# A change to a kernel

A Trainium2 kernel in raw Bass. Each change is traced through the code before it is run; then its result is given, and at the end why.

## The inputs

From the reference program:

~~~python
D_MODEL = 1024
BATCH = 1
SEQ = 256
DEPTH = 2
HEAD_DIM = 64
ROPE_THETA = 10000.0
NORM_EPS = 1e-6
Q_BLOCK = 128
NEG_INF = -1e30
NSA_Q_HEADS = 8
NSA_KV_HEADS = 2
NSA_GROUP = NSA_Q_HEADS // NSA_KV_HEADS
N_BRANCH = 3
CMP_LEN = 32
CMP_STRIDE = 16
CMP_HIDDEN = 256
SLC_LEN = 64
SLC_TOPN = 16
WIN_LEN = 512
FORCE_BONUS = 1e4
DIL_PAIRS = ((128, 1), (512, 4), (2048, 16))
DIL_N_GROUPS = len(DIL_PAIRS)
DIL_HEADS_PER_GROUP = 4
DIL_SLOT_HEADS = DIL_N_GROUPS * DIL_HEADS_PER_GROUP
DIL_MAX_WINDOW = max(w for w, _ in DIL_PAIRS)
SB_HEADS = D_MODEL // HEAD_DIM
D_FF = 2816
CONV_WIDTH = 3
NSA_Q_COLS = NSA_Q_HEADS * HEAD_DIM
NSA_KV_COLS = 2 * N_BRANCH * NSA_KV_HEADS * HEAD_DIM
NSA_GATE_COLS = NSA_Q_HEADS * N_BRANCH
DIL_COLS = 3 * DIL_SLOT_HEADS * HEAD_DIM
EVEN_IN = NSA_Q_COLS + NSA_KV_COLS + NSA_GATE_COLS + DIL_COLS
EVEN_OUT = NSA_Q_HEADS * HEAD_DIM + DIL_HEADS_PER_GROUP * HEAD_DIM
ODD_IN = 3 * SB_HEADS * HEAD_DIM
ODD_OUT = SB_HEADS * HEAD_DIM
def setup_inputs(seed: int = 0) -> dict:
    key = jax.random.key(seed)
    ks = jax.random.split(key, 13)
    n_even = (DEPTH + 1) // 2
    n_odd = DEPTH // 2
    f32 = jnp.float32
    def w(k, shape, fan_in):
        return jax.random.normal(k, shape, f32) * fan_in ** -0.5
    return {
        'x': jax.random.normal(ks[0], (BATCH, SEQ, D_MODEL), f32),
        'norm_g': 1.0 + 0.05 * jax.random.normal(ks[1], (DEPTH, 4, D_MODEL), f32),
        'even_w_in': w(ks[2], (n_even, D_MODEL, EVEN_IN), D_MODEL),
        'even_w_out': w(ks[3], (n_even, EVEN_OUT, D_MODEL), EVEN_OUT),
        'cmp_pe': 0.02 * jax.random.normal(ks[4], (n_even, 2, CMP_LEN, HEAD_DIM), f32),
        'cmp_w1': w(ks[5], (n_even, 2, CMP_LEN * HEAD_DIM, CMP_HIDDEN), CMP_LEN * HEAD_DIM),
        'cmp_w2': w(ks[6], (n_even, 2, CMP_HIDDEN, HEAD_DIM), CMP_HIDDEN),
        'odd_w_in': w(ks[7], (n_odd, D_MODEL, ODD_IN), D_MODEL),
        'odd_w_out': w(ks[8], (n_odd, ODD_OUT, D_MODEL), ODD_OUT),
        'ffn_w_up': w(ks[9], (DEPTH, D_MODEL, 2 * D_FF), D_MODEL),
        'ffn_conv_w': w(ks[10], (DEPTH, CONV_WIDTH, 2 * D_FF), CONV_WIDTH),
        'ffn_conv_b': 0.02 * jax.random.normal(ks[11], (DEPTH, 2 * D_FF), f32),
        'ffn_w_down': w(ks[12], (DEPTH, D_FF, D_MODEL), D_FF),
    }
def setup_inputs(seed=0):
    import zlib
    import numpy as np
    out = dict(_drawn_inputs(seed))
    spreads = {}
    factors = {}
    for name, (base, spread) in spreads.items():
        noise = np.random.default_rng([zlib.crc32(name.encode()), seed]).standard_normal(out[name].shape)
        drawn = base * np.exp(spread * noise) if base else spread * noise
        out[name] = jnp.asarray(drawn.astype(out[name].dtype))
    for name, factor in factors.items():
        out[name] = (out[name] * factor).astype(out[name].dtype)
    return out
~~~

## The kernel

This version passes the check below. Parts that the changes do not touch are left out, as marked.

~~~python
from contextlib import ExitStack
import numpy as np
import concourse.bass as bass
from concourse import mybir
F32 = mybir.dt.float32
F32R = mybir.dt.float32r
BF16 = mybir.dt.bfloat16
ALU = mybir.AluOpType
ACT = mybir.ActivationFunctionType
AX = mybir.AxisListType
P = 128
SEQ = 256
TT = SEQ // P
D = 1024
KT = D // P
HD = 64
EPS = 1e-6
NEG = -1e30
NSA_HEADS = 8
NSA_G = 2
NSA_PER = NSA_HEADS // NSA_G
BRANCH = 3
CMP_LEN = 32
CMP_STRIDE = 16
NC = (SEQ - CMP_LEN) // CMP_STRIDE + 1
CMP_H = 256
# ... lines 27 to 30 left out
SLOTS = 4
D_FF = 2816
FT = D_FF // P
TAPS = 3
SB_HEADS = 16
SCALE = HD ** -0.5
BLK = 512
UNIT = 4 * BLK
RING = 4
LOOK = 2
UP_CHUNKS = 2 * FT * P // BLK
EVEN_KT = (NSA_HEADS + SLOTS) * HD // P
STAGES = [("in0", 7 * 2 + 4), ("out0", 2 * EVEN_KT // 4), ("up0", UP_CHUNKS * 2), ("down0", 2 * FT // 4),
          ("in1", 6 * 2), ("out1", 2 * KT // 4), ("up1", UP_CHUNKS * 2), ("down1", 2 * FT // 4)]
FIRST_UNIT = {}
NUNITS = 0
for _name, _n in STAGES:
    FIRST_UNIT[_name] = NUNITS
# ... lines 49 to 54 stand in the diff
    with ctx:
        def sem(name):
            return ctx.enter_context(nc.semaphore(name))
        def sb(name, shape, dt=F32, c=ctx):
            return c.enter_context(nc.sbuf_tensor(name, shape, dt))
        h = sb("h", [P, TT, D])
        xn = sb("xn", [P, TT, D])
        xhi = sb("xhi", [P, KT, SEQ], F32R)
        xlo = sb("xlo", [P, KT, SEQ], F32R)
# ... lines 64 to 71 stand in the diff
        c_cmask = sb("c_cmask", [P, 2, TT, NC])
        c_mask = sb("c_mask", [P, NG + 1, SEQ], BF16)
        c_identf = sb("c_identf", [P, P])
        c_identb = sb("c_identb", [P, P], BF16)
        c_tri = sb("c_tri", [P, 2, P])
        c_wg = sb("c_wg", [P, KT, NSA_HEADS * BRANCH])
        wg_hi = sb("wg_hi", [P, KT, NSA_HEADS * BRANCH], F32R)
# ... lines 79 to 86 stand in the diff
        a = ctx.enter_context(ExitStack())
        vbuf = sb("vbuf", [P, TT, 1280], F32, a)
        qkT = sb("qkT", [P, 18, SEQ], F32, a)
# ... lines 90 to 98 left out
        mask_f = t12[:, 0, :, :].rearrange("p t (m c) -> p (t m) c", c=SEQ)
# ... lines 100 to 116 left out
        hid_hi = sb("hid_hi", [P, FT, SEQ], F32R, a)
        hid_lo = sb("hid_lo", [P, FT, SEQ], F32R, a)
        conv = sb("conv", [P, 2, 4, SEQ], F32, a)
        act_g = sb("act_g", [P, 2, 2, SEQ], F32, a)
        hidf = sb("hidf", [P, 2, 2, SEQ], F32, a)
# ... lines 122 to 138 stand in the diff
        x2_turned, x2_out, xb_pad, xb_sum, xb_hid, xb_split = (
            sem(s) for s in ("x2_turned", "x2_out", "xb_pad", "xb_sum", "xb_hid", "xb_split"))
        hid_gelu, hid_turned, hid_out = (sem(s) for s in ("hid_gelu", "hid_turned", "hid_out"))
        cmp_ready, kc_prod, kc_rot, vc_out, kc_turned, kc_out = (
            sem(s) for s in ("cmp_ready", "kc_prod", "kc_rot", "vc_out", "kc_turned", "kc_out"))
        cs_ready, cs_step, cs_exp, pc_turned, pc_out = (
            sem(s) for s in ("cs_ready", "cs_step", "cs_exp", "pc_turned", "pc_out"))
        it_scores, it_max, it_exp, it_coef, it_norm, it_turned, it_pT, it_pv, it_ohi, it_olo = (
            sem("it_" + s) for s in ("scores", "max", "exp", "coef", "norm", "turned", "pT", "pv", "ohi", "olo"))
        sb_z, sb_absd, sb_exp1, sb_ln, sb_spd, sb_cum, sb_prob, sb_pv, sb_ohi, sb_olo = (
            sem("sb_" + s) for s in ("z", "absd", "exp1", "ln", "spd", "cum", "prob", "pv", "ohi", "olo"))
        up_ident, up_tap1, up_free, up_gelu, up_hf, up_hi, up_lo = (
# ... lines 151 to 166 left out
        def ends(steps, first):
            u, found = first, {}
            for step in steps:
                if step[0] in ("unit", "cmp1"):
                    u += 1
                    if step[2] == 1:
# ... lines 173 to 180 stand in the diff
        @block.sync
        def _(sp):
            for t in range(TT):
                sp.dma_start(h[:, t, :], x[t * P:(t + 1) * P, :]).then_inc(x_in[t], 16)
            for u in range(RING):
                sp.dma_start(raw[:, u, :], weights[u]).then_inc(raw_in[u], 16)
            rounds = (NUNITS - RING) // RING
            with sp.Fori(0, rounds) as i:
                for s in range(RING):
                    sp.wait_ge(lo_done, RING * i + (s + 1))
                    sp.dma_start(raw[:, s, :], weights[bass.ds(RING * i + (RING + s), 1)]
                                 .rearrange("u p n -> (u p) n")).then_inc(raw_in[s], 16)
            for u in range(RING + rounds * RING, NUNITS):
# ... lines 194 to 214 stand in the diff
                    act.wait_ge(unit_used, at[0] - (RING - 1))
                act.copy(whi[:, slot, :], raw[:, slot, :]).then_inc(hi_done, 1)
            def split_ahead(u):
# ... lines 218 to 249 stand in the diff
                if step[0] in ("unit", "cmp1"):
                    split_ahead(u)
                    u += 1
                if step == ("unit", 0, 1):
                    act.wait_ge(unit_used, EVEN_END["unit", 0])
                    for t in range(TT):
                        src = ps[:, t, 0:4 * HD].rearrange("p (k d) -> p k d", d=HD).unsqueeze(2)
                        act.copy(xn[:, 0, t * BLK:(t + 1) * BLK].rearrange("p (k e d) -> p k e d", e=2, d=HD),
                                 src.to_broadcast([P, 4, 2, HD]))
                    act.copy(vbuf[:, :, V_SLC:BLK], ps[:, 0:2, V_SLC:BLK]).then_inc(in_free_act, 1)
                elif step == ("gate",):
                    act.wait_ge(gate_ready, 1)
                    act.activation(gates[:], ps[:, 7, 0:TT * 24].rearrange("p (t c) -> p t c", t=TT), ACT.Tanh,
                                   scale=0.5).then_inc(gate_tanh, 1)
# ... lines 264 to 291 left out
            def it_probs(n):
# ... lines 293 to 297 left out
                if kind == "dil":
                    act.activation(probs[:, s, 0:NG * w].rearrange("p (m c) -> p m c", c=w),
                                   psh[:, 4 * s:4 * s + NG, 0:w], ACT.Exp, bias=stat[:, s, 0:1],
                                   accum_out=stat[:, s, 4:5]).then_inc(it_exp, 1)
# ... lines 302 to 315 left out
            def it_hi(n):
                p0, p1, tile, tok = o_place(n)
                act.wait_ge(it_pv, n + 1)
                act.copy(xhi[p0:p1, tile, tok], ps[p0:p1, 6 + n % 2, 0:P]).then_inc(it_ohi, 1)
            it_probs(0)
            for n in range(NI + 1):
                if n + 1 < NI:
                    it_probs(n + 1)
                if n < NI:
                    it_pTout(n)
# ... lines 326 to 334 stand in the diff
                    act.wait_ge(unit_used, u0 + 2 + 2 * at)
                    for bank in range(2):
                        for m in (2 * bank, 2 * bank + 1):
                            act.activation(conv[:, par, m, :], psh[:, 4 * par + m, :], ACT.Identity,
                                           scale=c_conv[:, bass.ds(cofs + (4 * m + 2), 1)],
                                           bias=c_conv[:, bass.ds(cofs + (4 * m + 3), 1)]).then_inc(up_ident, 1)
                def gelu(par, at):
                    act.wait_ge(up_free, 1 + k0 + 1 + at)
                    act.activation(act_g[:, par], conv[:, par, 0:2, :], ACT.Gelu_apprx_tanh).then_inc(up_gelu, 1)
                def hidden_hi(par, at, tile):
                    act.wait_ge(up_hf, 1 + k0 + 1 + at)
# ... lines 346 to 349 left out
                with act.Fori(0, (UP_CHUNKS - 1) // 2) as i:
                    for j in range(2):
# ... lines 352 to 356 left out
                        if j == 0:
                            act.wait_ge(up_hf, 1 + k0 + 2 * i)
                        else:
                            act.wait_ge(up_hf, 1 + k0 + 2 * i + 1)
                        identities(par, 2 * i + (1 + j), (2 * i + (1 + j)) * 16 + layer * UP_CHUNKS * 16)
                        hidden_hi(1 - par, 2 * i + j, bass.ds(4 * i + 2 * j, 2))
                last = UP_CHUNKS - 1
# ... lines 364 to 370 stand in the diff
            for step in ODD_STEPS:
                if step[0] == "unit":
                    split_ahead(u)
                    u += 1
                    if step[2] == 1:
                        c = step[1]
                        act.wait_ge(unit_used, ODD_END["unit", c])
# ... lines 378 to 401 left out
            def sb_hi(n):
                act.wait_ge(sb_pv, n + 1)
                act.copy(xhi[:, n, :], ps[:, 6 + n % 2, 0:SEQ]).then_inc(sb_ohi, 1)
            sb_soft(0)
            for n in range(NP + 1):
                if n + 1 < NP:
                    sb_soft(n + 1)
                if n < NP:
                    sb_weights(n)
# ... lines 411 to 418 stand in the diff
                dve.wait_ge(hi_done, at + 1)
                dve.tensor_tensor(wlo[:, slot, :], raw[:, slot, :], whi[:, slot, :].bitcast(F32),
                                  ALU.subtract).then_inc(lo_done, 1)
            def split_ahead(u):
# ... lines 423 to 464 stand in the diff
                dve.wait_ge(unit_used, EVEN_END["unit", c])
                if c >= 2:
                    dve.wait_ge(staged, TT * (c - 1))
                parts = {1: [(0, 8, 0)], 2: [(0, 8, 0)], 3: [(0, 4, 0), (4, 8, 1)], 4: [(0, 8, 1)], 5: [(0, 4, 1)]}[c]
                for t in range(TT):
                    src = ps[:, bank + t, :].rearrange("p (h d) -> p h d", d=HD)
                    t1 = t12[:, 0, t, :].rearrange("p (h d) -> p h d", d=HD)
                    t2 = t12[:, 1, t, :].rearrange("p (h d) -> p h d", d=HD)
                    half = HD // 2
# ... lines 474 to 484 left out
            for step in EVEN_STEPS:
# ... lines 486 to 493 left out
                elif step == ("x2T",):
                    dve.wait_ge(x2_out, 2)
                    for kind in range(2):
                        for g in range(NSA_G):
                            v = x2[:, 2 * kind + g, :].rearrange("p (n k) -> p k n", k=8)
                            dst = xbf[:, kind, :].rearrange("p (k g n) -> p k g n", g=2, n=NC)
                            for kh in range(2):
                                ins = dve.tensor_tensor(
                                    dst[:, 8 * kh:8 * kh + 8, g, :], v[:, :, kh:kh + NC],
                                    c_pe2[:, kind, 8 * kh:8 * kh + 8].unsqueeze(2).to_broadcast([P, 8, NC]), ALU.add)
                            ins.then_inc(xb_sum, 1)
                    dve.wait_ge(xb_hid, 1)
                    dve.tensor_tensor(xb_lo[:, :, 0:CKT * 2 * NC], xbf[:],
                                      xb_hi[:, :, 0:CKT * 2 * NC].bitcast(F32), ALU.subtract).then_inc(xb_split, 1)
                elif step == ("hidT",):
# ... lines 509 to 514 stand in the diff
                    dve.tensor_tensor(kcr[:, 2, :], src, c_ropec[:, 0, :], ALU.mult)
                    dve.tensor_tensor(kcr[:, 3, 0:half], src[:, half:HD], c_ropec[:, 1, 0:half], ALU.mult)
                    dve.tensor_tensor(kcr[:, 3, half:HD], src[:, 0:half], c_ropec[:, 1, half:HD],
                                      ALU.mult).then_inc(kc_prod, 1)
                    dve.wait_ge(kc_prod, 1)
                    for k in range(2):
                        ins = dve.tensor_tensor(kcr[:, k, :], kcr[:, 2, :], kcr[:, 3, :], ALU.add)
# ... lines 522 to 598 left out
            def it_lo(n):
                kind, j, t = ITEMS[n]
                p0, p1, tile = (HD * (j % 2), HD * (j % 2) + HD, NSA_PER + j // 2) if kind == "dil" else (0, P, j)
                tok = slice(t * P, (t + 1) * P)
                dve.wait_ge(it_ohi, n + 1)
                dve.tensor_tensor(xlo[p0:p1, tile, tok], ps[p0:p1, 6 + n % 2, 0:P],
                                  xhi[p0:p1, tile, tok].bitcast(F32), ALU.subtract).then_inc(it_olo, 1)
# ... lines 606 to 612 left out
                    it_lo(n - 1)
            def plain_stage(name):
# ... lines 615 to 623 stand in the diff
                        dve.wait_ge(up_ident, 4 * (k0 + at) + 2 * (bank + 1))
                        for m in (2 * bank, 2 * bank + 1):
                            ins = dve.scalar_tensor_tensor(
                                conv[:, par, m, 1:SEQ], psh[:, 4 * par + m, 0:SEQ - 1],
                                c_conv[:, bass.ds(cofs + (4 * m + 1), 1)], conv[:, par, m, 1:SEQ], ALU.mult, ALU.add)
                        ins.then_inc(up_tap1, 1)
                    for bank in range(2):
                        dve.wait_ge(up_tap1, 2 * (k0 + at) + (bank + 1))
# ... lines 632 to 637 left out
                split_ahead(u0 + 1)
                taps(0, 0, layer * UP_CHUNKS * 16)
                with dve.Fori(0, (UP_CHUNKS - 1) // 2) as i:
                    for j in range(2):
                        for half in range(2):
                            v = u0 + 2 + 2 * j + half + LOOK
# ... lines 644 to 652 stand in the diff
                    split_ahead(u)
                    u += 1
                elif step[0] == "turn":
# ... lines 656 to 658 left out
                    dve.tensor_scalar(qkT[:, 4 * c:4 * c + 4, :], psh[:, b0:b0 + 4, :], SCALE if c < 2 else 1.0, None,
                                      ALU.mult).then_inc(turned_out, 1)
            def sb_soft(n):
                s, banks = n % 2, slice(2 * (n % 3), 2 * (n % 3) + 2)
                dve.wait_ge(sb_ln, n + 1)
                dve.scalar_tensor_tensor(sb_sp[:, s], ps[:, banks, 0:384], 0.0, sb_sp[:, s], ALU.max,
                                         ALU.add).then_inc(sb_spd, 1)
            def sb_lo(n):
                dve.wait_ge(sb_ohi, n + 1)
                dve.tensor_tensor(xlo[:, n, :], ps[:, 6 + n % 2, 0:SEQ], xhi[:, n, :].bitcast(F32),
                                  ALU.subtract).then_inc(sb_olo, 1)
            sb_soft(0)
            for n in range(NP + 1):
                if n + 1 < NP:
                    sb_soft(n + 1)
# ... lines 674 to 680 stand in the diff
            pool.memset(mhalf[:], -0.5).then_inc(half_set, 1)
# ... lines 682 to 697 stand in the diff
                    pool.wait_ge(rope_parts, TT * (c - 1) + t + 1)
                    if c == 2 and t == 0:
                        pool.wait_ge(x2_turned, 1)
                    if c >= 3 and t == 0:
# ... lines 702 to 710 stand in the diff
                    pool.tensor_tensor(hidf[:, par], act_g[:, par], conv[:, par, 2:4, :], ALU.mult).then_inc(up_hf, 1)
                    pool.wait_ge(up_hi, k0 + 1 + at)
                    pool.tensor_tensor(hid_lo[:, tile, :], hidf[:, par], hid_hi[:, tile, :].bitcast(F32),
                                       ALU.subtract).then_inc(up_lo, 1)
                with pool.Fori(0, (UP_CHUNKS - 1) // 2) as i:
                    for j in range(2):
# ... lines 717 to 745 stand in the diff
                pe.wait_ge(lo_done, u + 1)
                for b in range(4):
# ... lines 748 to 765 stand in the diff
                    c, half = step[1:]
                    if c >= 2 and half == 0:
                        if c == 2:
# ... lines 769 to 775 stand in the diff
                    for kt in range(KT):
                        for t in range(TT):
                            tok = slice(t * P, (t + 1) * P)
                            ins = three(ps[:, 7, t * 24:(t + 1) * 24], xhi[:, kt, tok], xlo[:, kt, tok],
                                        wg_hi[:, kt, :], wg_lo[:, kt, :], kt == 0 and t == 0, kt == KT - 1, True)
                    ins.then_inc(gate_ready, 1)
                elif step == ("x2T",):
                    pe.wait_ge(in_free_act, 1)
                    pe.wait_ge(gate_tanh, 1)
                    for kg in range(4):
                        for t in range(TT):
                            src = xn[:, 0, t * BLK + kg * P:t * BLK + (kg + 1) * P]
# ... lines 788 to 799 left out
                elif step[0] == "cmp1":
                    kind, half = step[1:]
# ... lines 802 to 805 left out
                    for b in range(8):
                        kt = 8 * half + b
                        win = slice(kt * 2 * NC, kt * 2 * NC + P)
                        cols = slice(b * CMP_H, (b + 1) * CMP_H)
                        ins = three(ps[:, 6 + kind, 0:CMP_H], xb_hi[:, kind, win], xb_lo[:, kind, win],
                                    whi[:, u % RING, cols], wlo[:, u % RING, cols], kt == 0, kt == CKT - 1)
                    ins.then_inc(unit_used, 1)
                    u += 1
                elif step == ("hidT",):
                    pe.wait_ge(hid_gelu, 1)
                    for kind in range(2):
                        for k in range(2):
                            o = (2 * kind + k) * 2 * NC
                            ins = pe.transpose(ps[:, 6, o:o + 2 * NC], hid[:, kind, k * P:(k + 1) * P],
# ... lines 820 to 825 stand in the diff
                    for g in range(NSA_G):
                        for k in range(2):
                            ins = pe.matmul(ps[0:NC, 6, g * HD:(g + 1) * HD], hidT[:, 2 + k, g * NC:(g + 1) * NC],
                                            c_w2[:, 1, k, :], start=k == 0, stop=k == 1)
                    ins.then_inc(cmp_ready, 1)
                elif step == ("kcT",):
                    pe.wait_ge(kc_rot, 1)
                    pe.transpose(ps[:, 7, 0:2 * NC], kcr[:, 0:2, :].rearrange("p k d -> p (k d)"), c_identf[0:2 * NC, 0:2 * NC]).then_inc(kc_turned, 1)
# ... lines 834 to 854 left out
            def it_qk(n):
                kind, j, t = ITEMS[n]
                s, w = n % 2, P * (t + 1)
                tok = slice(t * P, (t + 1) * P)
# ... lines 859 to 932 left out
                if n >= 1:
                    it_values(n - 1)
# ... lines 935 to 942 stand in the diff
                        slot = slots[half]
                        pe.wait_ge(lo_done, at[half] + 1)
                        for m in range(4):
                            for b in range(4):
                                kt = 4 * half + b
                                cols = slice(b * BLK + m * P, b * BLK + (m + 1) * P)
                                ins = three(psh[:, 4 * par + m, :], whi[:, slot, cols], wlo[:, slot, cols],
                                            xhi[:, kt, :], xlo[:, kt, :], kt == 0 and m % 2 == 0, kt == KT - 1, True)
                        ins.then_inc(unit_used, 1)
                up_chunk(0, (u0 % RING, (u0 + 1) % RING), (u0, u0 + 1))
                with pe.Fori(0, (UP_CHUNKS - 1) // 2) as i:
                    for j in range(2):
                        v = u0 + 2 + 2 * j
                        if j == 1:
                            pe.wait_ge(up_free, 1 + k0 + 2 * i + 1)
# ... lines 958 to 975 stand in the diff
                    pe.wait_ge(in_free_act, EVEN_ACT + c + 1)
                    if c >= 2:
                        pe.wait_ge(turned_out, EVEN_ROT + c - 1)
                    for tile in range(4):
                        for t in range(TT):
                            ins = pe.transpose(psq[:, 16 + 8 * (c % 2) + 2 * tile + t, :],
# ... lines 982 to 1032 left out
def lay_out(x, norm_g, even_w_in, even_w_out, cmp_pe, cmp_w1, cmp_w2, odd_w_in, odd_w_out, ffn_w_up, ffn_conv_w,
# ... lines 1034 to 1056 left out
    def up(layer):
        v = ffn_w_up[layer].reshape(D, 2, UP_CHUNKS, 2 * P).transpose(0, 2, 1, 3).reshape(D, 2 * D_FF)
        return blocks_in(v)
    weights = np.concatenate([in0[:6], c1[:2], in0[6:8], c1[2:], in0[8:], blocks_out(w_out0), up(0),
                              blocks_out(ffn_w_down[0]), blocks_in(odd_w_in[0]), blocks_out(odd_w_out[0]), up(1),
                              blocks_out(ffn_w_down[1])])
    assert weights.shape == (NUNITS, P, UNIT)
# ... lines 1064 to 1070 stand in the diff
    def rotary(pos):
        inv = np.power(f32(10000.0), -np.arange(HD // 2, dtype=f32) / f32(HD // 2)).astype(f32)
        ang = pos.astype(f32)[:, None] * inv[None, :]
        cos, sin = np.cos(ang), np.sin(ang)
        return np.stack([np.concatenate([cos, cos], 1), np.concatenate([-sin, sin], 1)])
    tab = rotary(np.arange(SEQ)).reshape(2, TT, P, HD).transpose(2, 0, 1, 3)
    rope = np.stack([tab * f32(SCALE), tab], axis=1)
    ends = np.arange(NC) * CMP_STRIDE + CMP_LEN - 1
    ropec = np.tile(rotary(ends), (1, 2, 1)).transpose(1, 0, 2)
    seen = ends[None, :] <= np.arange(SEQ)[:, None]
    cmask = np.stack([np.where(seen, 0.0, NEG), seen]).reshape(2, TT, P, NC).transpose(2, 0, 1, 3)
# ... lines 1082 to 1084 left out
    masks = np.where(np.stack(ok, 1), 0.0, NEG)
    tri = -np.stack([np.arange(P)[:, None] >= np.arange(P)[None, :], np.ones((P, P))], 1)
    arrays = dict(x=x.reshape(SEQ, D), weights=weights, wgate=wgate, cmpw2=cmpw2, pe2=pe2, gpre=gpre, gpost=gpost,
                  convw=convw, rope=rope.astype(f32), ropec=ropec.astype(f32), cmask=cmask.astype(f32),
                  masks=masks.astype(f32), identf=np.eye(P, dtype=f32),
                  tri=tri.astype(f32))
# ... lines 1091 to 1102 left out
~~~

## The check

Each version is built for the chip and then run in the instruction-level simulator with its race detector on. The run must end, and the outputs must be finite and agree with the reference within bounds. A version can fail by a data race, a semaphore race, a deadlock, NaN or inf, wrong values, a read of memory that it has not written, or a refusal by the build. The simulator fills memory that was never written with NaN and refuses most reads of bytes that still belong to an earlier tile. The race detector takes semaphore waits and drains, with what follows from them, as order. Queue order serves between TensorE's matmuls and transposes, except in the row-tile case below; on another engine it does not order a compute instruction's write after an earlier compute instruction's read, whatever the distance. It also counts as data races, when nothing orders them, two engines on one PSUM bank and 32-partition quadrant, reads included; two matmuls from different row tiles of one tiling mode into one bank and quadrant; and two Pool instructions in which different Q7 cores both read or both write the same 16 partitions, the cores being counted from each operand's start partition. A wait on an engine's compute instruction covers its earlier compute instructions. Most reads of SBUF or PSUM bytes last written under another tensor's name are refused, padding included.

## Change 1, to the kernel above

~~~diff
--- before.py
+++ after.py
@@ -49,6 +49,7 @@
     NUNITS += _n
 TQ, TDQ, TDK, TSLC, TWIN = 0, 4, 10, 16, 17
 V_KC, V_VC, V_SLC, V_WIN, V_DIL = 0, 128, 256, 384, 512
+TABLES, LATE = 3, 5
 def build(nc, x, weights, wgate, cmpw2, pe2, gpre, gpost, convw, rope, ropec, cmask, masks, identf, tri,
           out):
     ctx = ExitStack()
@@ -64,8 +65,8 @@
         raw = sb("raw", [P, RING, UNIT])
         whi = sb("whi", [P, RING, UNIT], F32R)
         wlo = sb("wlo", [P, RING, UNIT], F32R)
-        c_gpre = sb("c_gpre", [P, 4, KT])
-        c_gpost = sb("c_gpost", [P, 2, D])
+        c_gpre = sb("c_gpre", [P, D])
+        c_gpost = sb("c_gpost", [P, D])
         c_conv = sb("c_conv", [P, 2 * UP_CHUNKS * 4 * 4])
         c_rope = sb("c_rope", [P, 2, 2, TT, HD])
         c_ropec = sb("c_ropec", [2 * NC, 2, HD])
@@ -79,8 +80,7 @@
         wg_lo = sb("wg_lo", [P, KT, NSA_HEADS * BRANCH], F32R)
         c_w2 = sb("c_w2", [P, 2, 2, HD])
         c_pe2 = sb("c_pe2", [P, 2, CKT])
-        mean = sb("mean", [P, TT])
-        meanp = sb("meanp", [P, TT, 2])
+        meanh = sb("meanh", [P, 2, TT, 2])
         ms = sb("ms", [P, 2, TT])
         rstd = sb("rstd", [P, 2, TT])
         mhalf = sb("mhalf", [P, 1])
@@ -122,17 +122,18 @@
         ps = ctx.enter_context(nc.psum_tensor("ps", [P, 8, BLK], F32))
         psq = ps[:, :, :].rearrange("p b (q c) -> p (b q) c", c=P)
         psh = ps[:, :, :].rearrange("p b (q c) -> p (b q) c", c=SEQ)
-        const_in = sem("const_in")
+        ident_in, gpre_in, gpost_in, wg_in, tables_in, late_in = (
+            sem(s + "_in") for s in ("ident", "gpre", "gpost", "wg", "tables", "late"))
         x_in = [sem(f"x_in{t}") for t in range(TT)]
-        gpost_in = [sem(f"gpost_in{i}") for i in range(2)]
         out_done = sem("out_done")
         raw_in = [sem(f"raw_in{s}") for s in range(RING)]
         hi_done, lo_done, unit_used = sem("hi_done"), sem("lo_done"), sem("unit_used")
         half_set, mask_cast = sem("half_set"), sem("mask_cast")
-        pre_sq, pre_ms, pre_rstd, pre_xn, pre_tr, pre_xg, pre_hi, pre_lo = (
-            sem("pre_" + s) for s in ("sq", "ms", "rstd", "xn", "tr", "xg", "hi", "lo"))
-        post_sq, post_ms, post_rstd, post_y, post_h = (
-            sem(s) for s in ("post_sq", "post_ms", "post_rstd", "post_y", "post_h"))
+        pre_sq, pre_ms, pre_rstd, pre_xn, pre_tr, pre_hi, pre_lo = (
+            sem("pre_" + s) for s in ("sq", "ms", "rstd", "xn", "tr", "hi", "lo"))
+        y_done = [sem(f"y_done{t}") for t in range(TT)]
+        post_sq, post_ms, post_rstd, post_yg, post_h = (
+            sem(s) for s in ("post_sq", "post_ms", "post_rstd", "post_yg", "post_h"))
         in_free_act = sem("in_free_act")
         rope_parts, staged, turned, turned_out = sem("rope_parts"), sem("staged"), sem("turned"), sem("turned_out")
         wg_done, gate_ready, gate_tanh, gate_done = (sem(s) for s in ("wg_done", "gate_ready", "gate_tanh", "gate_done"))
@@ -173,8 +174,13 @@
                         found[step[:2]] = u
             return found
         EVEN_END, ODD_END = ends(EVEN_STEPS, FIRST_UNIT["in0"]), ends(ODD_STEPS, FIRST_UNIT["in1"])
-        Y_END = [[FIRST_UNIT[name] + (c * kts + kts - 1) // 4 + 1 for c in range(2)]
-                 for name, kts in (("out0", EVEN_KT), ("down0", FT), ("out1", KT), ("down1", FT))]
+        TILE_MAJOR = [(c, t) for t in range(TT) for c in range(2)]
+        HALF_MAJOR = [(c, t) for c in range(2) for t in range(TT)]
+        Y_ORDER = [TILE_MAJOR, HALF_MAJOR, HALF_MAJOR, HALF_MAJOR]
+        Y_BANK = (0, 4, 0, 4)
+        T_BANK = (4, 4, 0, 4)
+        def colhalf(c):
+            return slice(c * BLK, (c + 1) * BLK)
         def maps_of(n):
             return NG if ITEMS[n][0] == "dil" else 4
         block = ctx.enter_context(nc.Block())
@@ -194,21 +200,20 @@
                 sp.wait_ge(lo_done, u - RING + 1)
                 sp.dma_start(raw[:, u % RING, :], weights[u]).then_inc(raw_in[u % RING], 16)
             for t in range(TT):
-                sp.wait_ge(post_h, 3 * TT + t + 1)
+                sp.wait_ge(post_h, 2 * (3 * TT + t + 1))
                 sp.dma_start(out[t * P:(t + 1) * P, :], h[:, t, :]).then_inc(out_done, 16)
             sp.wait_ge(out_done, 16 * TT)
         @block.scalar
         def _(act):
-            consts = [(c_gpre, gpre), (c_identf, identf), (c_wg, wgate), (c_rope, rope), (mask_f, masks), (c_w2, cmpw2), (c_pe2, pe2), (c_ropec, ropec), (c_cmask, cmask),
-                      (c_tri, tri), (c_conv, convw)]
-            for dst, src in consts:
-                act.dma_start(dst if dst is mask_f else dst[:], src).then_inc(const_in, 16)
-            act.wait_ge(const_in, 16 * len(consts))
-            def load_gpost(p):
-                act.dma_start(c_gpost[:, p % 2, :], gpost[p:p + 1, :].partition_broadcast(P)
-                              .rearrange("p a n -> p (a n)")).then_inc(gpost_in[p % 2], 16)
-            load_gpost(0)
-            load_gpost(1)
+            def load_gain(dst, src, p, signal):
+                act.dma_start(dst[:], src[p:p + 1, :].partition_broadcast(P)
+                              .rearrange("p a n -> p (a n)")).then_inc(signal, 16)
+            def load(signal, *pairs):
+                for dst, src in pairs:
+                    act.dma_start(dst, src).then_inc(signal, 16)
+            load_gain(c_gpre, gpre, 0, gpre_in)
+            load(ident_in, (c_identf[:], identf))
+            load(wg_in, (c_wg[:], wgate))
             def split(slot, at, wait_used):
                 act.wait_ge(raw_in[slot], 16 * at[1])
                 if wait_used:
@@ -218,32 +223,50 @@
                 v = u + LOOK
                 if v < NUNITS:
                     split(v % RING, (v, v // RING + 1), v >= RING)
-            def pre(p):
+            def pre(p, between=None):
                 for t in range(TT):
-                    if p == 0:
-                        act.wait_ge(x_in[t], 16)
-                    else:
-                        act.wait_ge(post_h, (p - 1) * TT + t + 1)
-                    act.activation(xn[:, t, :], h[:, t, :], ACT.Square, scale=D ** -0.5,
-                                   accum_out=mean[:, t:t + 1]).then_inc(pre_sq, 1)
-                if p in (1, 2):
-                    load_gpost(p + 1)
-                for t in range(TT):
-                    act.wait_ge(pre_xg, p * TT + t + 1)
-                    act.copy(xhi[:, :, t * P:(t + 1) * P],
-                             xn[:, t, :].rearrange("p (k c) -> p k c", c=P)).then_inc(pre_hi, 1)
-            def post(p):
+                    for c in range(2):
+                        if p == 0:
+                            act.wait_ge(x_in[t], 16)
+                        else:
+                            act.wait_ge(post_h, 2 * ((p - 1) * TT + t) + c + 1)
+                        act.activation(xn[:, t, colhalf(c)], h[:, t, colhalf(c)], ACT.Square, scale=D ** -0.5,
+                                       accum_out=meanh[:, 0, t, c:c + 1]).then_inc(pre_sq, 1)
+                    if p > 0:
+                        pre_his(p, t)
+                        if t == 0:
+                            post_squares(p - 1, 1)
+                if p == 0:
+                    split(0, (0, 1), False)
+                    for t in range(TT):
+                        pre_his(p, t)
+                    split(1, (1, 1), False)
+                if p in (0, 1, 2):
+                    act.wait_ge(pre_xn, 2 * TT * (p + 1))
+                    load_gain(c_gpre, gpre, p + 1, gpre_in)
+                if p > 0:
+                    load_gain(c_gpost, gpost, p, gpost_in)
+            def pre_his(p, t):
                 for c in range(2):
-                    act.wait_ge(unit_used, Y_END[p][c])
-                    for t in range(TT):
-                        act.activation(xn[:, t, c * BLK:(c + 1) * BLK], ps[:, 2 * t + c, :], ACT.Square,
-                                       scale=D ** -0.5, accum_out=meanp[:, t, c:c + 1]).then_inc(post_sq, 1)
+                    act.wait_ge(pre_tr, 2 * (p * TT + t) + c + 1)
+                    act.copy(xhi[:, 4 * c:4 * c + 4, t * P:(t + 1) * P],
+                             ps[:, T_BANK[p] + 2 * t + c, :].rearrange("p (k c) -> p k c", c=P)).then_inc(pre_hi, 1)
+            def post_squares(p, part):
+                order = Y_ORDER[p]
+                cut = 2 if p == 0 else 3
+                for c, t in order[:cut] if part == 0 else order[cut:]:
+                    act.wait_ge(y_done[t], 2 * p + c + 1)
+                    act.activation(xn[:, t, colhalf(c)], ps[:, Y_BANK[p] + 2 * t + c, :], ACT.Square,
+                                   scale=D ** -0.5, accum_out=meanh[:, 1, t, c:c + 1]).then_inc(post_sq, 1)
             def plain_stage(name):
                 for u in range(FIRST_UNIT[name], FIRST_UNIT[name] + dict(STAGES)[name]):
                     split_ahead(u)
-            for u in range(LOOK):
-                split(u, (u, 1), False)
             pre(0)
+            load(tables_in, (c_rope[:], rope), (mask_f, masks), (c_pe2[:], pe2))
+            load(late_in, (c_w2[:], cmpw2), (c_ropec[:], ropec), (c_cmask[:], cmask), (c_tri[:], tri),
+                 (c_conv[:], convw))
+            load_gain(c_gpost, gpost, 0, gpost_in)
+            act.wait_ge(wg_in, 16)
             act.copy(wg_hi[:], c_wg[:]).then_inc(wg_done, 1)
             u = FIRST_UNIT["in0"]
             for step in EVEN_STEPS:
@@ -326,9 +349,10 @@
                 if n >= 1:
                     it_hi(n - 1)
             plain_stage("out0")
-            post(0)
+            post_squares(0, 0)
             def ffn(layer):
                 pre(2 * layer + 1)
+                act.wait_ge(late_in, 16 * LATE)
                 act.preload_act_table_set("gelu_apprx_tanh_and_others")
                 u0, k0 = FIRST_UNIT[f"up{layer}"], layer * UP_CHUNKS
                 def identities(par, at, cofs):
@@ -364,7 +388,7 @@
                 gelu(last % 2, last)
                 hidden_hi(last % 2, last, slice(2 * last, 2 * last + 2))
                 plain_stage(f"down{layer}")
-                post(2 * layer + 1)
+                post_squares(2 * layer + 1, 0)
             ffn(0)
             pre(2)
             u = FIRST_UNIT["in1"]
@@ -411,8 +435,9 @@
                 if n >= 1:
                     sb_hi(n - 1)
             plain_stage("out1")
-            post(2)
+            post_squares(2, 0)
             ffn(1)
+            post_squares(3, 1)
         @block.vector
         def _(dve):
             def split(slot, at):
@@ -423,42 +448,60 @@
                 v = u + LOOK
                 if v < NUNITS:
                     split(v % RING, v)
-            def pre(p):
+            def pre_ms_of(p, t):
+                dve.wait_ge(pre_sq, 2 * (p * TT + t + 1))
+                dve.tensor_scalar(ms[:, 0, t:t + 1], meanh[:, 0, t, 0:1], meanh[:, 0, t, 1:2], EPS, ALU.add,
+                                  ALU.add).then_inc(pre_ms, 1)
+            def pre_normed(p, t):
+                dve.wait_ge(gpre_in, 16 * (p + 1))
+                dve.wait_ge(pre_rstd, p * TT + t + 1)
+                for c in range(2):
+                    dve.scalar_tensor_tensor(xn[:, t, colhalf(c)], h[:, t, colhalf(c)], rstd[:, 0, t:t + 1],
+                                             c_gpre[:, colhalf(c)], ALU.mult, ALU.mult).then_inc(pre_xn, 1)
+            def pre_los(p, t):
+                tok = slice(t * P, (t + 1) * P)
+                for c in range(2):
+                    dve.wait_ge(pre_hi, 2 * (p * TT + t) + c + 1)
+                    dve.tensor_tensor(xlo[:, 4 * c:4 * c + 4, tok],
+                                      ps[:, T_BANK[p] + 2 * t + c, :].rearrange("p (k c) -> p k c", c=P),
+                                      xhi[:, 4 * c:4 * c + 4, tok].bitcast(F32), ALU.subtract).then_inc(pre_lo, 1)
+            def post_gain(p, t):
+                for k, (c, tile) in enumerate(Y_ORDER[p]):
+                    if tile != t:
+                        continue
+                    dve.wait_ge(post_sq, 4 * p + k + 1)
+                    dve.tensor_tensor(xn[:, t, colhalf(c)], ps[:, Y_BANK[p] + 2 * t + c, :], c_gpost[:, colhalf(c)],
+                                      ALU.mult).then_inc(post_yg, 1)
+            def post_residual(p, t):
+                k = [i for i, (c, tile) in enumerate(Y_ORDER[p]) if tile == t][-1]
+                dve.wait_ge(post_sq, 4 * p + k + 1)
+                dve.tensor_scalar(ms[:, 1, t:t + 1], meanh[:, 1, t, 0:1], meanh[:, 1, t, 1:2], EPS, ALU.add,
+                                  ALU.add).then_inc(post_ms, 1)
+                post_gain(p, t)
+                dve.wait_ge(post_yg, 2 * (TT * p + t + 1))
+                dve.wait_ge(post_rstd, TT * p + t + 1)
+                for c in range(2):
+                    dve.scalar_tensor_tensor(h[:, t, colhalf(c)], xn[:, t, colhalf(c)], rstd[:, 1, t:t + 1],
+                                             h[:, t, colhalf(c)], ALU.mult, ALU.add).then_inc(post_h, 1)
+            def junction(p):
+                dve.wait_ge(gpost_in, 16 * (p + 1))
                 for t in range(TT):
-                    dve.wait_ge(pre_sq, p * TT + t + 1)
-                    dve.tensor_scalar(ms[:, 0, t:t + 1], mean[:, t:t + 1], EPS, None, ALU.add).then_inc(pre_ms, 1)
-                for t in range(TT):
-                    dve.wait_ge(pre_rstd, p * TT + t + 1)
-                    dve.tensor_scalar(xn[:, t, :], h[:, t, :], rstd[:, 0, t:t + 1], None, ALU.mult).then_inc(pre_xn, 1)
-                for t in range(TT):
-                    dve.wait_ge(pre_tr, p * TT + t + 1)
-                    dve.tensor_tensor(xn[:, t, :].rearrange("p (k c) -> p k c", c=P), psq[:, 16 + 8 * t:24 + 8 * t, :],
-                                      c_gpre[:, p, :].unsqueeze(2).to_broadcast([P, KT, P]),
-                                      ALU.mult).then_inc(pre_xg, 1)
-                for t in range(TT):
-                    tok = slice(t * P, (t + 1) * P)
-                    dve.wait_ge(pre_hi, p * TT + t + 1)
-                    dve.tensor_tensor(xlo[:, :, tok], xn[:, t, :].rearrange("p (k c) -> p k c", c=P),
-                                      xhi[:, :, tok].bitcast(F32), ALU.subtract).then_inc(pre_lo, 1)
-            def post(p):
-                for t in range(TT):
-                    dve.wait_ge(post_sq, 2 * TT * p + TT + t + 1)
-                    dve.tensor_scalar(ms[:, 1, t:t + 1], meanp[:, t, 0:1], meanp[:, t, 1:2], EPS, ALU.add,
-                                      ALU.add).then_inc(post_ms, 1)
-                dve.wait_ge(gpost_in[p % 2], 16 * (p // 2 + 1))
-                for t in range(TT):
-                    dve.wait_ge(post_rstd, TT * p + t + 1)
-                    dve.scalar_tensor_tensor(xn[:, t, :], ps[:, 2 * t:2 * t + 2, :].rearrange("p b c -> p (b c)"),
-                                             rstd[:, 1, t:t + 1], c_gpost[:, p % 2, :], ALU.mult,
-                                             ALU.mult).then_inc(post_y, 1)
-                    dve.wait_ge(post_y, TT * p + t + 1)
-                    dve.tensor_tensor(h[:, t, :], h[:, t, :], xn[:, t, :], ALU.add).then_inc(post_h, 1)
-            for u in range(LOOK):
-                split(u, u)
-            dve.wait_ge(const_in, 16 * 11)
-            pre(0)
+                    post_residual(p, t)
+                    if p < 3:
+                        pre_ms_of(p + 1, t)
+                        pre_normed(p + 1, t)
+                        pre_los(p + 1, t)
+            for t in range(TT):
+                pre_ms_of(0, t)
+            for t in range(TT):
+                pre_normed(0, t)
+            pre_los(0, 0)
+            split(0, 0)
+            pre_los(0, 1)
+            split(1, 1)
             dve.wait_ge(wg_done, 1)
             dve.tensor_tensor(wg_lo[:], c_wg[:], wg_hi[:].bitcast(F32), ALU.subtract).then_inc(wg_done, 1)
+            dve.wait_ge(tables_in, 16 * TABLES)
             dve.wait_ge(mask_cast, 1)
             def rotate(c):
                 bank = 2 * (c % 2)
@@ -509,6 +552,7 @@
                     dve.wait_ge(hid_turned, 1)
                     dve.tensor_copy(hidT[:], ps[:, 6, 0:4 * 2 * NC].rearrange("p (k n) -> p k n", k=4)).then_inc(hid_out, 1)
                 elif step == ("cmp2",):
+                    dve.wait_ge(late_in, 16 * LATE)
                     dve.wait_ge(cmp_ready, 1)
                     half = HD // 2
                     src = ps[0:2 * NC, 7, 0:HD]
@@ -615,9 +659,8 @@
                 for u in range(FIRST_UNIT[name], FIRST_UNIT[name] + dict(STAGES)[name]):
                     split_ahead(u)
             plain_stage("out0")
-            post(0)
+            junction(0)
             def ffn(layer):
-                pre(2 * layer + 1)
                 u0, k0 = FIRST_UNIT[f"up{layer}"], layer * UP_CHUNKS
                 def taps(par, at, cofs):
                     for bank in range(2):
@@ -644,9 +687,8 @@
                             split(v % RING, 4 * i + v)
                         taps((1 + j) % 2, 2 * i + (1 + j), (2 * i + (1 + j)) * 16 + layer * UP_CHUNKS * 16)
                 plain_stage(f"down{layer}")
-                post(2 * layer + 1)
+                junction(2 * layer + 1)
             ffn(0)
-            pre(2)
             u = FIRST_UNIT["in1"]
             for step in ODD_STEPS:
                 if step[0] == "unit":
@@ -674,7 +716,7 @@
                 if n >= 1:
                     sb_lo(n - 1)
             plain_stage("out1")
-            post(2)
+            junction(2)
             ffn(1)
         @block.gpsimd
         def _(pool):
@@ -682,16 +724,17 @@
             pool.wait_ge(half_set, 1)
             pool.sem_inc(up_free, 1)
             pool.sem_inc(up_hf, 1)
-            def powers(p, which, ready, done):
-                for t in range(TT):
-                    pool.wait_ge(ready, TT * p + t + 1)
-                    pool.tensor_tensor(rstd[:, which, t:t + 1], ms[:, which, t:t + 1], mhalf[:], ALU.pow).then_inc(done, 1)
-            pool.wait_ge(const_in, 16 * 11)
+            def power(p, which, t, ready, done):
+                pool.wait_ge(ready, TT * p + t + 1)
+                pool.tensor_tensor(rstd[:, which, t:t + 1], ms[:, which, t:t + 1], mhalf[:], ALU.pow).then_inc(done, 1)
+            for t in range(TT):
+                power(0, 0, t, pre_ms, pre_rstd)
+            pool.wait_ge(ident_in, 16)
+            pool.wait_ge(tables_in, 16 * TABLES)
             pool.tensor_copy(c_mask[:], mask_f)
             pool.tensor_copy(c_identb[:], c_identf[:]).then_inc(mask_cast, 1)
             pool.memset(xb_hi[:, :, CKT * 2 * NC:].bitcast(F32), 0.0)
             pool.memset(xb_lo[:, :, CKT * 2 * NC:].bitcast(F32), 0.0).then_inc(xb_pad, 1)
-            powers(0, 0, pre_ms, pre_rstd)
             for c in range(1, 6):
                 n = 256 if c == 5 else 512
                 for t in range(TT):
@@ -702,9 +745,13 @@
                         pool.wait_ge(turned, c - 2)
                     pool.tensor_tensor(xn[:, c % 2, t * BLK:t * BLK + n], t12[:, 0, t, 0:n], t12[:, 1, t, 0:n],
                                        ALU.add).then_inc(staged, 1)
-            powers(0, 1, post_ms, post_rstd)
+            def junction(p):
+                for t in range(TT):
+                    power(p, 1, t, post_ms, post_rstd)
+                    if p < 3:
+                        power(p + 1, 0, t, pre_ms, pre_rstd)
+            junction(0)
             def ffn(layer):
-                powers(2 * layer + 1, 0, pre_ms, pre_rstd)
                 k0 = layer * UP_CHUNKS
                 def hidden(par, at, tile):
                     pool.wait_ge(up_gelu, k0 + 1 + at)
@@ -717,29 +764,28 @@
                         hidden(j, 2 * i + j, bass.ds(4 * i + 2 * j, 2))
                 last = UP_CHUNKS - 1
                 hidden(last % 2, last, slice(2 * last, 2 * last + 2))
-                powers(2 * layer + 1, 1, post_ms, post_rstd)
+                junction(2 * layer + 1)
             ffn(0)
-            powers(2, 0, pre_ms, pre_rstd)
-            powers(2, 1, post_ms, post_rstd)
+            junction(2)
             ffn(1)
         @block.tensor
         def _(pe):
-            def pre(p):
-                for t in range(TT):
-                    pe.wait_ge(pre_xn, p * TT + t + 1)
-                    for k in range(KT):
-                        ins = pe.transpose(psq[:, 16 + 8 * t + k, :], xn[:, t, k * P:(k + 1) * P], c_identf[:])
+            def pre(p, t):
+                for c in range(2):
+                    pe.wait_ge(pre_xn, 2 * (p * TT + t) + c + 1)
+                    for k in range(4 * c, 4 * c + 4):
+                        ins = pe.transpose(psq[:, 4 * T_BANK[p] + 8 * t + k, :], xn[:, t, k * P:(k + 1) * P], c_identf[:])
                     ins.then_inc(pre_tr, 1)
             def three(out, s_hi, s_lo, m_hi, m_lo, start, stop, shared=False):
                 pe.matmul(out, s_hi, m_hi, start=start, stop=False, skip_group_check=shared)
                 pe.matmul(out, s_hi, m_lo, start=False, stop=False, skip_group_check=shared)
                 return pe.matmul(out, s_lo, m_hi, start=False, stop=stop, skip_group_check=shared)
+            def tile_block(slot, b, kt, ohi, olo, t, out, start, stop):
+                cols, tok = slice(b * BLK, (b + 1) * BLK), slice(t * P, (t + 1) * P)
+                return three(out, ohi[:, kt, tok], olo[:, kt, tok], whi[:, slot, cols], wlo[:, slot, cols], start, stop)
             def token_block(slot, b, kt, ohi, olo, banks, start, stop):
-                cols = slice(b * BLK, (b + 1) * BLK)
                 for t in range(TT):
-                    tok = slice(t * P, (t + 1) * P)
-                    ins = three(ps[:, banks[t], :], ohi[:, kt, tok], olo[:, kt, tok], whi[:, slot, cols],
-                                wlo[:, slot, cols], start, stop)
+                    ins = tile_block(slot, b, kt, ohi, olo, t, ps[:, banks[t], :], start, stop)
                 return ins
             def in_unit(u, bank, half):
                 slot = u % RING
@@ -748,18 +794,44 @@
                     kt = 4 * half + b
                     ins = token_block(slot, b, kt, xhi, xlo, (bank, bank + 1), kt == 0, kt == KT - 1)
                 ins.then_inc(unit_used, 1)
-            def out_proj(name, p, kts, ohi, olo):
-                u0 = FIRST_UNIT[name]
-                for blk in range(2 * kts):
+            def first_units(u0, p):
+                for t in range(TT):
+                    for kt in range(KT):
+                        u, b = u0 + kt // 4, kt % 4
+                        if b == 0:
+                            pe.wait_ge(pre_lo, 2 * (p * TT + t) + kt // 4 + 1)
+                            pe.wait_ge(lo_done, u + 1)
+                        ins = tile_block(u % RING, b, kt, xhi, xlo, t, ps[:, t, :], kt == 0, kt == KT - 1)
+                        if t == TT - 1 and b == 3:
+                            ins.then_inc(unit_used, 1)
+                    if t == 0:
+                        pre(p, 1)
+            def out_proj(name, p, kts, ohi, olo, ready=None):
+                u0, y0 = FIRST_UNIT[name], Y_BANK[p]
+                tail = 2 * kts - 8
+                def block_of(blk, tiles):
                     c, kt, u, b = blk // kts, blk % kts, u0 + blk // 4, blk % 4
                     if b == 0:
                         pe.wait_ge(lo_done, u + 1)
-                    ins = token_block(u % RING, b, kt, ohi, olo, (c, 2 + c), kt == 0, kt == kts - 1)
-                    if b == 3:
-                        ins.then_inc(unit_used, 1)
-            pe.wait_ge(const_in, 16 * 11)
-            pre(0)
-            pe.wait_ge(pre_lo, TT)
+                    if ready is not None and c == 0 and kt % 2 == 0:
+                        ready(kt // 2)
+                    for t in tiles:
+                        ins = tile_block(u % RING, b, kt, ohi, olo, t, ps[:, y0 + 2 * t + c, :], kt == 0, kt == kts - 1)
+                        if kt == kts - 1:
+                            ins.then_inc(y_done[t], 1)
+                    if b == 3 and tiles[-1] == TT - 1:
+                        if kt == kts - 1:
+                            pe.wait_ge(y_done[TT - 1], 2 * p + c + 1)
+                            pe.sem_inc(unit_used, 1)
+                        else:
+                            ins.then_inc(unit_used, 1)
+                for blk in range(tail):
+                    block_of(blk, range(TT))
+                for t in range(TT):
+                    for blk in range(tail, 2 * kts):
+                        block_of(blk, (t,))
+            pe.wait_ge(ident_in, 16)
+            pre(0, 0)
             u = FIRST_UNIT["in0"]
             for step in EVEN_STEPS:
                 if step[0] == "unit":
@@ -769,7 +841,10 @@
                             pe.wait_ge(in_free_act, 1)
                         else:
                             pe.wait_ge(rope_parts, TT * (c - 2))
-                    in_unit(u, 2 * (c % 2), half)
+                    if c > 0:
+                        in_unit(u, 2 * (c % 2), half)
+                    elif half == 1:
+                        first_units(u - 1, 0)
                     u += 1
                 elif step == ("gate",):
                     pe.wait_ge(wg_done, 2)
@@ -820,6 +895,7 @@
                                                c_identf[0:2 * NC, 0:2 * NC])
                     ins.then_inc(hid_turned, 1)
                 elif step == ("cmp2",):
+                    pe.wait_ge(late_in, 16 * LATE)
                     pe.wait_ge(hid_out, 1)
                     for k in range(2):
                         pe.matmul(ps[0:2 * NC, 7, 0:HD], hidT[:, k, :], c_w2[:, 0, k, :], start=k == 0, stop=k == 1)
@@ -935,8 +1011,9 @@
             pe.wait_ge(it_olo, NI)
             out_proj("out0", 0, EVEN_KT, xhi, xlo)
             def ffn(layer):
-                pre(2 * layer + 1)
-                pe.wait_ge(pre_lo, TT * (2 * layer + 2))
+                for t in range(TT):
+                    pre(2 * layer + 1, t)
+                pe.wait_ge(pre_lo, 2 * TT * (2 * layer + 2))
                 u0, k0 = FIRST_UNIT[f"up{layer}"], layer * UP_CHUNKS
                 def up_chunk(par, slots, at):
                     for half in range(2):
@@ -958,18 +1035,20 @@
                         else:
                             pe.wait_ge(up_free, 1 + k0 + 2 * i)
                         up_chunk((1 + j) % 2, (v % RING, (v + 1) % RING), (4 * i + v, 4 * i + v + 1))
-                pe.wait_ge(up_lo, k0 + UP_CHUNKS)
-                out_proj(f"down{layer}", 2 * layer + 1, FT, hid_hi, hid_lo)
+                out_proj(f"down{layer}", 2 * layer + 1, FT, hid_hi, hid_lo,
+                         lambda chunk: pe.wait_ge(up_lo, k0 + chunk + 1))
             ffn(0)
-            pre(2)
-            pe.wait_ge(pre_lo, TT * 3)
+            pre(2, 0)
             u = FIRST_UNIT["in1"]
             for step in ODD_STEPS:
                 if step[0] == "unit":
                     c, half = step[1:]
                     if c >= 2 and half == 0:
                         pe.wait_ge(in_free_act, EVEN_ACT + c - 1)
-                    in_unit(u, 2 * (c % 2), half)
+                    if c > 0:
+                        in_unit(u, 2 * (c % 2), half)
+                    elif half == 1:
+                        first_units(u - 1, 2)
                     u += 1
                 else:
                     c = step[1]
@@ -1064,7 +1143,7 @@
     wgate = w[:, gate0:dil0].reshape(KT, P, NSA_HEADS * BRANCH).transpose(1, 0, 2)
     cmpw2 = cmp_w2[0].reshape(2, 2, P, HD).transpose(2, 0, 1, 3)
     pe2 = cmp_pe[0].reshape(2, CKT, 2, HD).transpose(2, 3, 0, 1).reshape(P, 2, CKT)
-    gpre = norm_g[:, 0::2].reshape(4, KT, P).transpose(2, 0, 1)
+    gpre = norm_g[:, 0::2].reshape(4, D)
     gpost = norm_g[:, 1::2].reshape(4, D)
     taps = np.concatenate([ffn_conv_w, ffn_conv_b[:, None]], axis=1)
     convw = taps.reshape(2, 4, 2, UP_CHUNKS, 2, P).transpose(5, 0, 3, 2, 4, 1).reshape(P, -1)
~~~

### Trace

**Step 1. The hunks, in order.**
- Constants `TABLES, LATE = 3, 5`.
- `c_gpre` becomes `[P, D]`, `c_gpost` `[P, D]`; `meanh` replaces `mean` and `meanp`.
- Semaphores: `const_in` splits into six, `y_done[t]` and `post_yg` are new, `pre_xg` and `post_y` go.
- `Y_ORDER`, `Y_BANK`, `T_BANK`, `colhalf` are new.
- SP: `post_h` is counted in halves.
- ACT: loads reordered, `pre` in halves with `split(0)` and `split(1)` inside it, `post_squares` in two parts.
- DVE: `pre_ms_of`, `pre_normed`, `pre_los`, `post_residual`, `junction`; a new opening order with its two splits interleaved.
- `late_in` waits on three engines.
- Pool: `power` per tile, `junction`, masks later.
- PE: `pre(p, t)`, `tile_block`, `first_units`, tile-split tail in `out_proj`, per-chunk `up_lo` waits.
- Host: `gpre` layout `[4, D]`.

**Step 2. Space and shapes.** `c_gpre` grows from 4·8·4 = 128 to 4096 bytes, `c_gpost` shrinks from 8192 to 4096, `meanh` is 32 bytes. Use falls. `gpre[p:p+1, :]` matches `reshape(4, D)`.

**Step 3. Gain reloads.** Can a DMA overwrite a row still being read? `pre(p)` for p = 0, 1, 2 waits `pre_xn` ≥ 2·TT·(p+1): 4, 8, 12, so both tiles have consumed `c_gpre`. The wait also covers DVE's earlier `post_gain(p-1, ·)`, hence `c_gpost`. For p = 3 that wait is skipped, but `pre_his(3, 1)` waits `pre_tr` 16, which comes after PE's wait for `pre_xn` 16. Each semaphore has one DMA in flight at a time. These are ordered.

**Step 4. The opening on ACT.** `pre(0)` squares four halves (`pre_sq` 4), then runs, in this order:
- `split(0, (0, 1), False)`, giving `hi_done` = 1;
- `pre_his(0, 0)`, which waits `pre_tr` 1 and 2;
- `pre_his(0, 1)`, which waits `pre_tr` 2·(0+1)+0+1 = 3, then 4;
- `split(1, (1, 1), False)`, giving `hi_done` = 2.

So `hi_done` = 2 stands behind `pre_tr` = 4.

**Step 5. The opening on DVE.** `pre_ms_of` and `pre_normed` for both tiles use Pool's `power(0, 0, t, ...)`, which waits only `half_set` and `pre_ms`. `pre_xn` therefore reaches 4. Next:
- `pre_los(0, 0)` waits `pre_hi` 1 and 2, giving `pre_lo` = 2;
- `split(0, 0)` waits `hi_done` 1, giving `lo_done` = 1;
- `pre_los(0, 1)` waits `pre_hi` 3 and 4;
- `split(1, 1)` waits `hi_done` 2, giving `lo_done` = 2.

So `lo_done` = 2 stands behind `pre_hi` = 4.

**Step 6. The opening on PE.** `pe.wait_ge(ident_in, 16)` is met by its one load. `pre(0, 0)` waits `pre_xn` 1 and 2, transposes into banks 4 and 5, and gives `pre_tr` = 2. At ("unit", 0, 0) nothing is issued: `c > 0` is false and `half == 1` is false. At ("unit", 0, 1) `first_units(u - 1, 0)` runs with u0 = 0, since `FIRST_UNIT["in0"]` is 0. The list of `EVEN_STEPS` is left out, but the first call of `first_units` for p = 0 can only be reached in this branch.

**Step 7. Can `first_units` finish tile 0?** By hand for t = 0:
- kt = 0: u = 0, waits `pre_lo` ≥ 1 and `lo_done` ≥ 1. Both are met.
- kt = 1 to 3: no wait, matmuls into bank 0.
- kt = 4: u = 0 + 4//4 = 1, b = 0, waits `pre_lo` ≥ 2 (met) and `lo_done` ≥ u + 1 = 2.

`lo_done` is 1 here. By Step 5, its next increment needs `pre_los(0, 1)`, so `pre_hi` ≥ 3. By Step 4, that needs `pre_tr` ≥ 3. The only source of `pre_tr` 3 for p = 0 is `pre(0, 1)`, and the printed PE code calls it only at

`if t == 0:` / `pre(p, 1)`

which sits after the whole `for kt in range(KT)` loop of tile 0. PE is held inside that loop at kt = 4.

**Step 8. Is there another way out?** Could another split raise `lo_done`? `split_ahead` on both engines follows the opening: ACT's is in `EVEN_STEPS` after `pre(0)`, DVE's after `split(1, 1)`. Even ACT's own `split(1, ...)` is held behind `pre_his(0, 1)`. Could PE pass the wait and run the transposes early? The wait is on PE's own stream ahead of them, and the Trainium skill's TensorE page grants only a pull-ahead of LDWEIGHTS, with matmuls staying in program order; transposes are matmuls with transpose mode. The cycle is complete:
- PE waits `lo_done` 2, from DVE;
- DVE waits `pre_hi` 3, from ACT;
- ACT waits `pre_tr` 3, from PE.

No timing opens it.

**Step 9. Does p = 2 share the fault?** There, `plain_stage("down0")` has already split the first two units of in1 (LOOK is 2), so `lo_done` does not depend on tile 1. `first_units(u0, 2)` overwrites bank 0 only after `pre_lo` 9 and bank 1 after `pre_lo` 11, past the reads of the transposes there. The cycle belongs to p = 0 alone.

**Step 10. The output tail.** out0: kts = 6, tail = 4, so blocks 4 to 11 run per tile, giving order (0,0), (1,0), (0,1), (1,1), as `TILE_MAJOR` says. Down: tail = 36; the split of u0 + 12 needs `unit_used` u0 + 9, reached at block 35. out1: block 7 waits `y_done[1]` ≥ 5 before `sem_inc`. PE's own wait orders that increment, so the counts agree.

**Step 11. Anything earlier than the hang?** Before kt = 4, banks 4 and 5 pass PE → `pre_tr` → ACT → `pre_hi` → DVE. Bank 0 is touched by PE alone. `xn` halves pass ACT → `pre_sq` → DVE → `pre_xn` → PE. `meanh`, `ms` and `rstd` are chained by `pre_sq`, `pre_ms` and `pre_rstd`. `c_identf` and `c_gpre` are covered by `ident_in` and `gpre_in`. The `tensor_scalar` form with one pointer scalar and the immediate `EPS`, and the DVE ops with one PSUM input, are legal. Nothing fails earlier in these lines.

**Step 12. Weighing.** The one fault found is the cycle of Step 7. It is certain on every schedule and is met in the first projection unit, before any output. The forecast is that the run stops with PE, DVE and ACT waiting on one another at `lo_done` 2, `pre_hi` 3 and `pre_tr` 3.

Verdict before the run: it deadlocks (chance of passing: 3 in 100).

### Result

The version deadlocked.

~~~text
DeadlockException: Deadlock detected!
simulate(): machine quiescent with 53 timeline(s) still parked — deadlock:
  core 0 I-1132: parked on SemWait { wait: SyncWait { sync_type: semaphore, id: 123, ant_name: Some("pre_hi"), wait_mode: sem_ge_imm, wait_value: Some(3), wait_reg: None }, receive_overhead_ns: 7 }
  core 0 I-136: parked on SemWait { wait: SyncWait { sync_type: semaphore, id: 122, ant_name: Some("pre_tr"), wait_mode: sem_ge_imm, wait_value: Some(3), wait_reg: None }, receive_overhead_ns: 8 }
  core 0 I-2095: parked on SemWait { wait: SyncWait { sync_type: semaphore, id: 104, ant_name: Some("tables_in"), wait_mode: sem_ge_imm, wait_value: Some(48), wait_reg: None }, receive_overhead_ns: 35 }
[cut]
~~~

## Trying a fix

Step 7 found this cycle: `pre_hi` 3 is DVE's wait in `pre_los(0, 1)`, `pre_tr` 3 is ACT's in `pre_his(0, 1)`. `tables_in` 48 is Pool behind ACT's later loads; PE's line is likely cut. A repair must free `lo_done` 2 from tile 1; both engines' `split(1, ...)` move ahead.

~~~diff
--- before.py
+++ after.py
@@ -239,7 +239,7 @@
                 if p == 0:
                     split(0, (0, 1), False)
-                    for t in range(TT):
-                        pre_his(p, t)
+                    pre_his(p, 0)
                     split(1, (1, 1), False)
+                    pre_his(p, 1)
                 if p in (0, 1, 2):
                     act.wait_ge(pre_xn, 2 * TT * (p + 1))
@@ -498,6 +498,6 @@
             pre_los(0, 0)
             split(0, 0)
+            split(1, 1)
             pre_los(0, 1)
-            split(1, 1)
             dve.wait_ge(wg_done, 1)
             dve.tensor_tensor(wg_lo[:], c_wg[:], wg_hi[:].bitcast(F32), ALU.subtract).then_inc(wg_done, 1)
~~~

`hi_done` 2 now needs only `raw_in[1]` and tile 0's `pre_tr`, and `lo_done` 2 follows without `pre_hi` 3. PE can finish tile 0, reach `pre(0, 1)` and release ACT, DVE and then `tables_in`. No count, buffer or bank changes, and all four splits still precede `split_ahead`. The remaining risk is a race the hang hid in the later junctions or left-out lines; the printed waits around banks, `xn` and the gain reloads look complete. Chance of passing: 85 in 100.

The patched version passed the check.

The pass confirms that the cycle was the only fault the check saw; the patched version was not run on a chip. The patch cures it; `pre_his(0, 1)` on ACT and `pre_los(0, 1)` on DVE now follow `raw_in[1]`. Neither hunk ran alone. "A repair must free `lo_done` 2 from tile 1" is false: issuing `pre(0, 1)` before kt = 4 also serves. "Needs only `raw_in[1]` and tile 0's `pre_tr`" is false: `raw_in[0]` and `x_in` stand earlier on ACT.

## Why change 1 failed

The rule is in the code: each engine meets its waits in stream order, so a cycle of waits never opens. In the first kernel both engines ran their opening splits before `pre(0)`, and PE transposed both tiles before any unit.

A chip would hang too: the Trainium skill's page "Debugging Trainium Hangs" lists an unsatisfiable set of semaphore waits as a cause.

The trace in hindsight. The forecast was right. Step 7 decided it, with Steps 4 and 5 supplying the ACT and DVE orders; PE's side rests on the code.

Step 12 is false in "met in the first projection unit": PE is held at kt = 4, where u = 0 + 4//4 = 1, the second unit; tile 0's four blocks of unit 0 are issued before it. Step 1 is false in "`const_in` splits into six": its eleven loads go to five semaphores, and `gpost_in`, which already existed as a pair, becomes a single one.

Step 6 noted that `EVEN_STEPS` is left out and did not need it. The findings of Steps 3, 9, 10 and 11 that nothing else fails are supported by the patched version's pass, since it changes only where `split(1, ...)` stands in the opening on ACT and DVE. Step 9's limit to p = 0 fits the repair, which leaves p = 2 as it was.

To carry over. When work is reordered on engines that wait on one another, write out each stream's waits and check that the producer of every awaited value does not stand behind that wait, on its own stream or through the waits of other engines.
